# A change to a kernel

A Trainium2 kernel in raw Bass. Each change is traced through the code before it is run; then its result is given, and at the end why.

## The inputs

From the reference program:

~~~python
D_MODEL = 1024
BATCH = 1
SEQ = 512
DEPTH = 1
CHUNK = 64
N_META = 16
SB_HEADS = 4
SB_HEAD_DIM = 64
SB_WIDTH = SB_HEADS * SB_HEAD_DIM
SSM_WIDTH = D_MODEL // 2
SSM_GROUP = 16
SSM_GROUPS = SSM_WIDTH // SSM_GROUP
SSM_STATE = 64
FFN_DIM = ((8 * D_MODEL // 3 + 127) // 128) * 128
CONV_WIDTH = 3
Q_BLOCK = 128
N_BRANCH = 2
IN_WIDTH = 3 * SB_WIDTH + SSM_WIDTH + N_BRANCH * D_MODEL
RMS_EPS = 1e-6
DT_MIN = 1e-3
DT_MAX = 1e-1
A_RE_MAX = -1e-4
kernel_name = "hybrid_stickbreak_s5_convffn"
_drawn_inputs = setup_inputs
def setup_inputs(seed: int = 0) -> dict:
    key = jax.random.key(seed)
    ks = jax.random.split(key, 24)
    f32 = jnp.float32
    nrm = lambda k, shape, s: (jax.random.normal(k, shape, f32) * s).astype(f32)
    n_idx = jnp.arange(SSM_STATE, dtype=f32)
    log_step = jax.random.uniform(ks[8], (DEPTH, SSM_GROUPS), f32,
                                  math.log(DT_MIN), math.log(DT_MAX))
    return {
        "x": nrm(ks[0], (BATCH, SEQ, D_MODEL), 1.0),
        "meta_tokens": nrm(ks[1], (N_META, D_MODEL), 1.0),
        "norm1_g": 1.0 + nrm(ks[2], (DEPTH, D_MODEL), 0.01),
        "w_in": nrm(ks[3], (DEPTH, D_MODEL, IN_WIDTH), D_MODEL ** -0.5),
        "q_norm_g": 1.0 + nrm(ks[4], (DEPTH, SB_HEAD_DIM), 0.01),
        "k_norm_g": 1.0 + nrm(ks[5], (DEPTH, SB_HEAD_DIM), 0.01),
        "ssm_a_re": -0.5 * (1.0 + nrm(ks[6], (DEPTH, SSM_GROUPS, SSM_STATE), 0.01)),
        "ssm_a_im": math.pi * n_idx + nrm(ks[7], (DEPTH, SSM_GROUPS, SSM_STATE), 0.01),
        "ssm_log_step": log_step,
        "ssm_b_re": nrm(ks[9], (DEPTH, SSM_GROUPS, SSM_STATE, SSM_GROUP), (2 * SSM_GROUP) ** -0.5),
        "ssm_b_im": nrm(ks[10], (DEPTH, SSM_GROUPS, SSM_STATE, SSM_GROUP), (2 * SSM_GROUP) ** -0.5),
        "ssm_c_re": nrm(ks[11], (DEPTH, SSM_GROUPS, SSM_GROUP, SSM_STATE), (2 * SSM_STATE) ** -0.5),
        "ssm_c_im": nrm(ks[12], (DEPTH, SSM_GROUPS, SSM_GROUP, SSM_STATE), (2 * SSM_STATE) ** -0.5),
        "ssm_d": nrm(ks[13], (DEPTH, SSM_GROUPS, SSM_GROUP), 1.0),
        "w_glu": nrm(ks[14], (DEPTH, SSM_WIDTH, SSM_WIDTH), SSM_WIDTH ** -0.5),
        "b_glu": nrm(ks[15], (DEPTH, SSM_WIDTH), 0.01),
        "w_attn_proj": nrm(ks[16], (DEPTH, SB_WIDTH, D_MODEL), SB_WIDTH ** -0.5),
        "w_ssm_proj": nrm(ks[17], (DEPTH, SSM_WIDTH, D_MODEL), SSM_WIDTH ** -0.5),
        "w_o": nrm(ks[18], (DEPTH, D_MODEL, D_MODEL), D_MODEL ** -0.5),
        "norm2_g": 1.0 + nrm(ks[19], (DEPTH, D_MODEL), 0.01),
        "w_up": nrm(ks[20], (DEPTH, D_MODEL, 2 * FFN_DIM), D_MODEL ** -0.5),
        "conv_w": nrm(ks[21], (DEPTH, CONV_WIDTH, 2 * FFN_DIM), CONV_WIDTH ** -0.5),
        "conv_b": nrm(ks[22], (DEPTH, 2 * FFN_DIM), 0.01),
        "w_down": nrm(ks[23], (DEPTH, FFN_DIM, D_MODEL), FFN_DIM ** -0.5),
    }
def setup_inputs(seed=0):
    import zlib
    import numpy as np
    out = dict(_drawn_inputs(seed))
    spreads = {}
    factors = {'norm1_g': 8.0,
     'q_norm_g': 8.0,
     'k_norm_g': 8.0,
     'ssm_a_re': 64.0,
     'ssm_a_im': 40.408,
     'ssm_log_step': 40.328,
     'ssm_b_re': 57.776,
     'ssm_b_im': 57.92,
     'ssm_c_re': 57.32,
     'ssm_c_im': 57.576,
     'b_glu': 58.151,
     'norm2_g': 31.598,
     'conv_b': 32.596}
    for name, (base, spread) in spreads.items():
        noise = np.random.default_rng([zlib.crc32(name.encode()), seed]).standard_normal(out[name].shape)
        drawn = base * np.exp(spread * noise) if base else spread * noise
        out[name] = __import__('jax').numpy.asarray(drawn.astype(out[name].dtype))
    for name, factor in factors.items():
        out[name] = (out[name] * factor).astype(out[name].dtype)
    return out
~~~

## The kernel

This version passes the check below. Parts that the changes do not touch are left out, as marked.

~~~python
from contextlib import ExitStack
import concourse.bass as bass
from concourse import mybir
F32 = mybir.dt.float32
F32R = mybir.dt.float32r
BF16 = mybir.dt.bfloat16
ALU = mybir.AluOpType
ACT = mybir.ActivationFunctionType
P = 128
D = 1024
SEQ = 512
META = 16
L = META + SEQ
LATE0 = 12
LL = L - LATE0
HL, HLL = L // 2, LL // 2
KD = D // P
HEADS, DH = 4, 64
SBW = HEADS * DH
SW = 512
GROUPS, GH, ST = 32, 16, 64
KS = SW // P
PAIRS = GROUPS // 2
# ... lines 24 to 29 left out
T8 = 8
NC = L // T8
RP = PAIRS // 4
ROUNDS = 4
UT = 11
# ... lines 35 to 47 left out
 S_T1, S_T2, S_PHI) = range(18)
U_SSM, U_K, U_Q, U_V, U_GATE, U_GLU, U_LAST, U_PROJ, U_WO, U_UP, U_DOWN, U_END = \
# ... lines 50 to 55 stand in the diff
           (1, 0, 0, 256, 528), (2, 0, 1, 256, 528),
           (3, 0, 2, 256, 528), (3, 272, 3, 384, 528), (3, 416, 4, 512, 528))
# ... lines 58 to 68 left out
VALUE_BANK = (0, 0, 0, 4)
STEPS = {0: [("angle", 0)], 1: [("angle", 1)], 2: [("columns", 0), ("angle", 2)],
# ... lines 71 to 83 stand in the diff
         12: [("u_read", 2), ("toep", 1), ("y_write", 0)],
         14: [("u_read", 3), ("toep", 2), ("y_write", 1)],
         16: [("toep", 3), ("y_write", 2)], 18: [("y_write", 3)], 19: [("y_read", 0)]}
WO_FIRST = (6, 3)
GLU_BANKS = (0, 2, 6, 4)
NORM_BANK = (4, 6, 6, 4)
TURN_BANK = (4, 4)
HOUTS = 3
# ... lines 92 to 106 left out
def hybrid_trunk(nc, x, meta_tokens, norm1_g, w_in, q_norm_g, k_norm_g, ssm_a_re, ssm_a_im,
# ... lines 108 to 112 left out
    with ctx:
        def alloc(stack, name, shape, dt=F32):
            return stack.enter_context(nc.sbuf_tensor(name, shape, dt))
        def sb(name, shape, dt=F32):
            return alloc(ctx, name, shape, dt)
        def sem(name):
            return ctx.enter_context(nc.semaphore(name))
        ps = ctx.enter_context(nc.psum_tensor("ps", [P, 8, 512], F32))
        raw = [sb(f"raw{i}", [P, UT * P]) for i in range(2)]
# ... lines 122 to 125 left out
        hT = sb("hT", [P, KD, L])
        ident = sb("ident", [P, P])
# ... lines 128 to 137 left out
        mix = ExitStack()
# ... lines 139 to 142 left out
        HOUT = 2 * RP * (T8 + 1) * GH
        v_at = hout_end - HOUTS * HOUT - 2 * L
        vT = [gates[:, v_at + i * L:v_at + (i + 1) * L] for i in range(2)]
        gate = [gates[:, i * LL:(i + 1) * LL] for i in range(16)]
        qk = ExitStack()
        qT = alloc(qk, "qT", [P, 2, L])
        kT = alloc(qk, "kT", [P, 2, L])
        diag = kT[:].rearrange("p a b -> p (a b)")[:, 0:(NXT + 1) * P]\
            .rearrange("p (i c) -> p i c", c=P)
        qk.close()
        ma = [alloc(mix, f"ma{i}", [P, LL]) for i in range(2)]
# ... lines 154 to 159 stand in the diff
        negtri = alloc(mix, "negtri", [P, P], F32R)
        negones = alloc(mix, "negones", [P, P], F32R)
        ident_bf = alloc(mix, "ident_bf", [P, P], BF16)
        mask = alloc(mix, "mask", [P, P], BF16)
        mask_last = alloc(mix, "mask_last", [P, META], BF16)
        g1 = alloc(mix, "g1", [P, KD])
        early = ExitStack()
        turning = ExitStack()
        uy = alloc(turning, "uy", [P, 2, T8, NC])
        turning.close()
        mod = alloc(early, "mod", [P, 4, RP, NC])
        uc = alloc(early, "uc", [P, 2, 2 * RP, NC])
        given = ExitStack()
        braw = alloc(given, "braw", [P, 2, PAIRS, GH])
        given.close()
# ... lines 175 to 181 stand in the diff
        kern = alloc(early, "kern", [GH, 2 * RP, P])
        toep = alloc(early, "toep", [P, 2 * RP, P])
        xst = alloc(early, "xst", [P, 2, RP, NC])
        skip_i = alloc(early, "skip_i", [GH, GROUPS, GH])
        colc = alloc(early, "colc", [P, P])
        sm = alloc(early, "sm", [P, 18, PAIRS])
        pw = alloc(early, "pw", [P, 2, T8 + 1, PAIRS])
# ... lines 189 to 199 left out
        gh = alloc(under, "gh", [P, KS, L], F32R)
        gl = alloc(under, "gl", [P, KS, L], F32R)
# ... lines 202 to 204 left out
        mh = alloc(scr, "mh", [P, KD, LL], F32R)
        ml = alloc(scr, "ml", [P, KD, LL], F32R)
# ... lines 207 to 238 left out
        unit_done = sem("unit_done")
        drained = sem("drained")
# ... lines 241 to 244 left out
        masks_set = sem("masks_set")
# ... lines 246 to 253 left out
        xt_a = sem("xt_a")
        xt_d = sem("xt_d")
        w_scaled = sem("w_scaled")
# ... lines 257 to 272 left out
        pw_set = sem("pw_set")
        ang_set = sem("ang_set")
        sin_set = sem("sin_set")
# ... lines 276 to 282 stand in the diff
        win_set = sem("win_set")
        kern_set = sem("kern_set")
# ... lines 285 to 292 left out
        y_ps = sem("y_ps")
# ... lines 294 to 327 left out
        gl_set = sem("gl_set")
# ... lines 329 to 334 left out
        mh_set = sem("mh_set")
# ... lines 336 to 359 left out
        pool_link = sem("pool_link")
        def psum2(bank, width, part=slice(0, P)):
            return ps[part, bank:bank + 2, 0:width]
# ... lines 363 to 377 left out
        def map_part(eng, link, r, c, t):
            pr = slice(r * RP, (r + 1) * RP)
            shape = [P, RP, T8 + 1, GH]
            a = [pw[:, i, :, pr].rearrange("p n r -> p r n").unsqueeze(3).broadcast_to(shape)
                 for i in range(2)]
            b = [ct[:, i, pr, :].unsqueeze(2).broadcast_to(shape) for i in range(2)]
            t = t[:, 0:RP * (T8 + 1) * GH].rearrange("p (r n h) -> p r n h", r=RP, h=GH)
            o = hout[r % HOUTS][:, c]
            link(eng.tensor_tensor(o, a[0], b[c], ALU.mult))
            link(eng.tensor_tensor(t, a[1], b[1 - c], ALU.mult))
            link(eng.tensor_tensor(o, o, t, ALU.subtract if c else ALU.add))
        def halves(ap, width):
            return ap.rearrange("p (b c) -> p b c", c=width)
# ... lines 391 to 399 left out
        def both(ap):
            return ap[:, 0], ap[:, 1]
        def cmul(eng, link, o, a, b, t):
            link(eng.tensor_tensor(o[0], a[0], b[0], ALU.mult))
            link(eng.tensor_tensor(t, a[1], b[1], ALU.mult))
            link(eng.tensor_tensor(o[0], o[0], t, ALU.subtract))
            link(eng.tensor_tensor(o[1], a[0], b[1], ALU.mult))
            link(eng.tensor_tensor(t, a[1], b[0], ALU.mult))
            link(eng.tensor_tensor(o[1], o[1], t, ALU.add))
        def move_taps(eng, r):
            eng.wait_ge(kern_set, r + 1)
            if r:
                eng.wait_ge(y_ps, r)
            eng.wait_ge(masks_set, 3)
            for j in range(T8):
                p0 = GH * (T8 - 1 - j)
                eng.dma_start(toep[p0:p0 + GH, :, GH * j:P],
                              kern[:, :, 0:P - GH * j]).then_inc(kern_out[r], 16)
        block = ctx.enter_context(nc.Block())
        @block.sync
        def _(sp):
            def in_cols(c0):
                return w_in[0].rearrange("(k p) c -> p k c", p=P)[:, :, c0:c0 + P]
            def load(slot, parts):
                at = 0
                for src in parts:
                    n = src.shape[1] * src.shape[2]
                    sp.dma_start(raw[slot][:, at:at + n].rearrange("p (k c) -> p k c", c=src.shape[2]),
                                 src).then_inc(raw_in[slot], 16)
# ... lines 429 to 485 left out
            def u_read(r):
                sp.wait_ge(u_out[r], 16)
                if r >= 2:
                    sp.wait_ge(y_ps, r - 1)
                src = u_dram[r * P:(r + 1) * P].rearrange("(g h) j c -> j h g c", h=GH)
                for j in range(T8):
                    p0 = GH * (T8 - 1 - j)
                    sp.dma_start(uc[p0:p0 + GH, r % 2], src[j]).then_inc(u_in[r], 16)
            def toep_move(r):
                move_taps(sp, r)
            def y_write(r):
                sp.wait_ge(yg_set, r + 1)
                dst = y_dram[r * P:(r + 1) * P].rearrange("(g h) j c -> j h g c", h=GH)
                for j in range(T8):
                    sp.dma_start(dst[j], yg[GH * j:GH * (j + 1)]).then_inc(y_out[r], 16)
            def y_read(_):
                for r in range(ROUNDS):
                    sp.wait_ge(y_out[r], 16 * T8)
                sp.wait_ge(st_set, ROUNDS)
                sp.wait_ge(y_ps, ROUNDS)
# ... lines 506 to 508 left out
            for done in range(U_UP - 2):
                if done < U_PLAIN:
                    sp.wait_ge(unit_done, done + 1)
# ... lines 512 to 539 left out
        def _(pool):
# ... lines 541 to 547 left out
            pool.memset(ones[:], 1.0).then_inc(masks_set, 1)
            pool.wait_ge(masks_set, 1)
# ... lines 550 to 554 left out
            pool.memset(pw[:, 1, 0, :], 0.0).then_inc(masks_set, 1)
            pool.wait_ge(masks_set, 2)
            link(pool.memset(chunk[:, 0:1], 0.0))
# ... lines 558 to 567 stand in the diff
                    n *= s
                v = pt[:, 0:n]
# ... lines 570 to 573 left out
                return v.rearrange("p (a b c) -> p a b c", b=shape[1], c=shape[2])
            def plain_weights(unit):
# ... lines 576 to 583 stand in the diff
                link(pool.tensor_tensor(s(o), s(a), s(b), op))
            def small():
# ... lines 586 to 589 left out
                link(pool.tensor_scalar(s(S_COS), s(S_T1), -2.0, 1.0, ALU.mult, ALU.add))
# ... lines 591 to 604 left out
            def powers():
# ... lines 606 to 609 left out
                pool.nop().then_inc(pw_set, 1)
            def b_factor():
                pool.wait_ge(bc_in, 16 * BC_DMAS)
                f = [sm[:, c, :].unsqueeze(2).broadcast_to([P, PAIRS, GH]) for c in (S_FR, S_FI)]
                cmul(pool, link, both(bb), both(braw), f, tmp(PAIRS, GH))
                for g in range(2):
# ... lines 616 to 626 stand in the diff
                     tmp(RP, T8, GH))
                pool.nop().then_inc(g_ready, 1)
            def output_map(r, parts):
                if r >= HOUTS:
                    pool.wait_ge(y_ps, r - HOUTS + 1)
                for c in parts:
                    map_part(pool, link, r, c, pt)
                pool.nop().then_inc(h_pool, 1)
# ... lines 635 to 640 stand in the diff
            input_map(0)
            pool.wait_ge(ct_set, 1)
            pool.wait_ge(xt_ps, 2 * KD)
            output_map(0, (0, 1))
            output_map(1, (0, 1))
# ... lines 646 to 655 stand in the diff
            link(pool.affine_select(out=tri, in_=tri, compare_op=ALU.is_ge, fill=0.0,
                                    base=0, pattern=[[-1, P]], channel_multiplier=1))
            link(pool.tensor_copy(negtri[:], tri))
            link(pool.tensor_copy(ident_bf[:], ident[:]))
# ... lines 660 to 667 left out
            pool.affine_select(out=mask_last[:], in_=mask_last[:], compare_op=ALU.is_gt,
                               fill=NEG, base=first, pattern=[[1, META]],
                               channel_multiplier=-1).then_inc(masks_set, 1)
            pool.wait_ge(masks_set, 4)
            pool.wait_ge(rb_set, 1)
            for k in range(KD):
                pool.tensor_tensor(hT[:, k, :], hT[:, k, :], rb[:], ALU.mult).then_inc(h_raw, 1)
            for m in range(KD):
                pool.wait_ge(m_gated, m + 1)
                pool.tensor_tensor(ma[m % 2][:], ma[m % 2][:], mb[m % 2][:], ALU.add)\
                    .then_inc(m_sum, 1)
            for m in range(KD):
                pool.wait_ge(h_sq, m + 1)
                if m == 0:
                    pool.tensor_copy(acc[:], sqh[0][:]).then_inc(h_acc, 1)
                else:
                    pool.wait_ge(h_acc, m)
                    pool.tensor_tensor(acc[:], acc[:], sqh[m % 2][:], ALU.add).then_inc(h_acc, 1)
            def product(f, s):
                pool.wait_ge(silu_a, f + 1)
                pool.wait_ge(cv_v, f * 2 + 2)
                pool.tensor_tensor(cv[s][:, 1], cv[s][:, 0], cv[s][:, 1], ALU.mult)\
                    .then_inc(act_p, 1)
# ... lines 691 to 694 left out
        def _(act):
            link = linker(act, act_link)
            def split(unit, slot, n):
                act.wait_ge(raw_in[slot], (unit - slot) * 16 + 32)
                if not isinstance(unit, int) or unit >= 2:
                    act.wait_ge(unit_done, unit - 1)
                act.activation(hi[slot][:, 0:n * P], raw[slot][:, 0:n * P], ACT.Copy)\
                    .then_inc(hi_ready, 1)
# ... lines 703 to 730 left out
            def turned_x(part):
                c0, c1 = XPARTS[part]
                for k in range(0, KD, 2):
                    act.wait_ge(xt_ps, part * KD + k + 1)
                    act.activation(hT[:, k, c0:c1], ps[:, x_bank(part, k), 0:c1 - c0], ACT.Copy)\
                        .then_inc(xt_a, 1)
            act.wait_ge(masks_set, 1)
# ... lines 738 to 757 left out
            act.nop().then_inc(hi_ready, U_PLAIN)
            act.wait_ge(xt_a, KD)
            act.wait_ge(xt_d, KD)
# ... lines 761 to 771 left out
            def norm(i):
# ... lines 773 to 788 left out
            def turns(i):
# ... lines 790 to 796 left out
            def prep(r):
                act.wait_ge(g_t, r + 1)
# ... lines 799 to 802 left out
                if r:
                    act.wait_ge(kern_out[r - 1], 16 * T8)
# ... lines 805 to 809 left out
            def turn_v(t):
# ... lines 811 to 814 left out
            def readout(r):
                act.preload_act_table_set("gelu_apprx_tanh_and_others")
                act.wait_ge(y_ps, r + 1)
                if r:
                    act.wait_ge(y_out[r - 1], 16 * T8)
# ... lines 820 to 822 left out
                if r == ROUNDS - 1:
                    act.wait_ge(masks_set, 4)
# ... lines 825 to 828 left out
            def head(h):
# ... lines 830 to 832 left out
                act.activation(k2[h % 2][own, :], kT[own, h // 2], ACT.Copy).then_inc(kh_set, 1)
# ... lines 834 to 836 left out
            def scores(h):
# ... lines 838 to 862 left out
            def suffix(h):
# ... lines 864 to 878 left out
            def values(h):
# ... lines 880 to 892 left out
            def gelu(i):
# ... lines 894 to 899 left out
            steps = {"norm": norm, "prep": prep, "readout": readout, "spread": spread,
# ... lines 901 to 903 left out
            def evacuate(unit):
                if unit < U_HEADS:
                    act.wait_ge(unit_done, unit + 1)
# ... lines 907 to 920 left out
                if is_glu(unit):
                    act.wait_ge(unit_done, unit + 1)
# ... lines 923 to 929 left out
            def glu_hi(unit):
                act.wait_ge(av_ps, HEADS)
                for mm in range(2):
                    m = 2 * (unit - U_GLU) + mm
                    act.wait_ge(glu_val, m + 1)
                    act.activation(sh[:, m], gt[mm][:], ACT.Copy).then_inc(sh_set, 1)
# ... lines 936 to 942 left out
            def tiles_of(unit):
                return 6 if U_PROJ <= unit < U_WO else KD
            for unit in range(U_PROJ):
# ... lines 946 to 950 left out
                split(unit + 2, unit % 2, tiles_of(unit + 2))
                if unit >= U_HEADS:
                    evacuate(unit)
                for name, i in STEPS.get(unit, []):
                    if name in steps:
                        steps[name](i)
                if is_glu(unit):
                    glu_hi(unit)
            def mixed_hi(m):
                act.wait_ge(m_sum, m + 1)
                act.activation(mh[:, m], ma[m % 2][:], ACT.Copy).then_inc(mh_set, 1)
            open_gates(0)
            open_gates(1)
            for m in range(KD):
                unit = U_PROJ + m
                split(unit + 2, unit % 2, tiles_of(unit + 2))
# ... lines 967 to 971 left out
            for m in range(KD):
# ... lines 973 to 980 left out
                act.activation(sqh[m % 2][:], hT[:, m, LATE0:L], ACT.Square).then_inc(h_sq, 1)
# ... lines 982 to 986 left out
            act.activation(rb[:, 0:LL], rb[:, 0:LL], ACT.Exp, scale=-0.5).then_inc(r2_a, 1)
            act.preload_act_table_set("silu_and_others")
            def cast_product(f, s):
                act.wait_ge(act_p, f + 1)
                act.activation(ah[:, bass.ds(f, 1), :].rearrange("p a c -> p (a c)"), cv[s][:, 1],
                               ACT.Copy).then_inc(ah_set, 1)
# ... lines 993 to 1016 left out
            def turned(m, s, stored):
# ... lines 1018 to 1020 left out
                act.activation(yt[s][:], ps[:, 4 + s, :].rearrange("p (t c) -> p t c", c=P),
                               ACT.Copy).then_inc(yt_set, 1)
# ... lines 1023 to 1036 left out
        def _(dve):
            link = linker(dve, dve_link)
            def split(unit, slot, n):
                dve.wait_ge(hi_ready, unit + 1)
                dve.tensor_tensor(lo[slot][:, 0:n * P], raw[slot][:, 0:n * P],
                                  hi[slot][:, 0:n * P].bitcast(F32), ALU.subtract)\
                   .then_inc(lo_ready, 1)
# ... lines 1044 to 1067 left out
            def turned_x(part):
                c0, c1 = XPARTS[part]
                for k in range(1, KD, 2):
                    dve.wait_ge(xt_ps, part * KD + k + 1)
                    dve.tensor_copy(hT[:, k, c0:c1], ps[:, x_bank(part, k), 0:c1 - c0])\
                       .then_inc(xt_d, 1)
# ... lines 1074 to 1097 left out
            dve.tensor_copy(g1[:], ps[:, 0, P:P + KD]).then_inc(g1_set, 1)
# ... lines 1099 to 1112 left out
            dve.nop().then_inc(lo_ready, U_PLAIN)
# ... lines 1114 to 1119 left out
            dve.tensor_tensor(skip_i[:], ident[0:GH, 0:GH].unsqueeze(1)
                              .broadcast_to([GH, GROUPS, GH]),
                              colc[0:GH, ROW_SKIP:ROW_SKIP + GROUPS].unsqueeze(2)
                              .broadcast_to([GH, GROUPS, GH]), ALU.mult)
            for k in range(KD):
# ... lines 1125 to 1136 stand in the diff
            def angle(part):
                ang, n = rot[:, 1], rot[:, 0]
                if part == 0:
                    link(dve.tensor_scalar(s(S_PHI), s(S_TH), float(T8), None, ALU.mult))
# ... lines 1141 to 1144 left out
                    dve.wait_ge(masks_set, 3)
# ... lines 1146 to 1155 left out
            def turns(i):
# ... lines 1157 to 1159 left out
            def columns(i):
# ... lines 1161 to 1172 left out
            def norm(i):
# ... lines 1174 to 1182 left out
            def prep(r):
# ... lines 1184 to 1187 left out
            def state(r):
# ... lines 1189 to 1211 left out
                if r:
                    dve.wait_ge(y_ps, r)
# ... lines 1214 to 1219 left out
                forward(1, ALU.add).then_inc(st_set, 1)
            def turn_v(t):
# ... lines 1222 to 1227 left out
            def readout(r):
# ... lines 1229 to 1242 left out
            def scores(h):
# ... lines 1244 to 1264 left out
                for n, b in enumerate(BANKS):
# ... lines 1266 to 1269 left out
                    dve.scalar_tensor_tensor(aw[:, o], ps[:, 4 + b, 0:BANK_COLS[b]], 0.0,
                                             aw[:, o], ALU.max, ALU.add).then_inc(soft_set, 1)
# ... lines 1272 to 1274 left out
            def suffix(h):
# ... lines 1276 to 1284 left out
            def values(h):
# ... lines 1286 to 1305 left out
            def gelu(i):
                for r in (2 * i, 2 * i + 1):
                    dve.wait_ge(gh_set, r + 1)
                    dve.tensor_tensor(by_chunk(gl[:, r]), token_order(yT[:, r]),
                                      by_chunk(gh[:, r]).bitcast(F32), ALU.subtract)\
                       .then_inc(gl_set, 1)
# ... lines 1312 to 1317 left out
            def glu_lo(unit):
                for mm in range(2):
                    m = 2 * (unit - U_GLU) + mm
                    dve.wait_ge(sh_set, m + 1)
                    dve.tensor_tensor(sl[:, m], gt[mm][:], sh[:, m].bitcast(F32), ALU.subtract)\
                       .then_inc(sl_set, 1)
            def evacuate(unit):
# ... lines 1325 to 1331 stand in the diff
            def tiles_of(unit):
                return 6 if U_PROJ <= unit < U_WO else KD
# ... lines 1334 to 1343 stand in the diff
            def mixed_lo(m):
                dve.wait_ge(mh_set, m + 1)
                dve.tensor_tensor(ml[:, m], ma[m % 2][:], mh[:, m].bitcast(F32), ALU.subtract)\
                   .then_inc(ml_set, 1)
            for m in range(KD):
                unit = U_PROJ + m
                split(unit + 2, unit % 2, tiles_of(unit + 2))
# ... lines 1351 to 1353 left out
                dve.wait_ge(unit_done, unit + 1)
                if m >= 2:
                    dve.wait_ge(m_sum, m - 1)
                    dve.wait_ge(ml_set, m - 1)
                b = 4 - 4 * (m % 2)
                dve.tensor_tensor(halves(ma[m % 2][:], HLL), psum2(b, HLL), halves(gate[m], HLL),
                                  ALU.mult)
                dve.tensor_tensor(halves(mb[m % 2][:], HLL), psum2(b + 2, HLL),
                                  halves(gate[KD + m], HLL), ALU.mult).then_inc(m_gated, 1)
            mixed_lo(KD - 2)
            mixed_lo(KD - 1)
            def z_lo(m):
                dve.wait_ge(zh_set, m + 1)
                dve.scalar_tensor_tensor(xl[:, m, 0:LL], hT[:, m, LATE0:L],
                                         cols[:, COL_N2 + m:COL_N2 + m + 1],
                                         xh[:, m, 0:LL].bitcast(F32), ALU.mult, ALU.subtract)\
                   .then_inc(z_ready, 1)
            dve.wait_ge(h_raw, KD)
            for m in range(KD):
                unit = U_WO + m
                dve.wait_ge(unit_done, unit + 1)
                dve.tensor_tensor(halves(hT[:, m, LATE0:L], HLL), psum2(4 + 2 * (m % 2), HLL),
                                  halves(hT[:, m, LATE0:L], HLL), ALU.add).then_inc(h_set, 1)
# ... lines 1377 to 1387 left out
            newton(rb[:, 0:LL], nv[:], sqh[0][:]).then_inc(r2_set, 1)
            dve.wait_ge(r2_set, 1)
            def product_lo(f, s_):
                dve.wait_ge(ah_set, f + 1)
                at = bass.ds(f, 1)
                dve.tensor_tensor(al[:, at, :].rearrange("p a c -> p (a c)"), cv[s_][:, 1],
                                  ah[:, at, :].bitcast(F32).rearrange("p a c -> p (a c)"),
                                  ALU.subtract).then_inc(al_set, 1)
            def up(f, s_, tiles=KD):
                for part in range(2):
                    dve.wait_ge(unit_done, f * 2 + (U_UP + 1 + part))
                    if part == 0 and not (isinstance(f, int) and f < 2):
                        dve.wait_ge(cv_v, f * 2 - 2)
                    dve.tensor_tensor(halves(ut[s_][:, part], HLL), psum2(4 * s_ + 2 * part, HLL),
                                      halves(rb[:, 0:LL], HLL), ALU.mult).then_inc(up_v, 1)
# ... lines 1403 to 1424 left out
            def down(m, s_):
# ... lines 1426 to 1428 left out
                dve.wait_ge(unit_done, m * 2 + (U_DOWN + 2))
                if not (isinstance(m, int) and m < 2):
                    dve.wait_ge(yt_ps, m - 1)
                dve.tensor_tensor(yo[s_][:], ps[:, s_, :],
                                  hT[:, bass.ds(m, 1), META:L].rearrange("p a c -> p (a c)"),
                                  ALU.add).then_inc(y_add, 1)
# ... lines 1435 to 1442 left out
        def _(pe):
# ... lines 1444 to 1451 left out
            def product(slot, tile0, count, bank, width, pair, col0, ready=None, first=0,
                        stride=1, total=None, seen=0):
                total = count if total is None else total
                for k in range(count):
                    if ready is not None:
                        pe.wait_ge(ready, seen + first + k + 1)
                    ins = three([ps[:, bank + c, 0:width] for c in range(2)],
                                wtile(slot, tile0 + k * stride),
                                lambda a, c: pair[a][:, first + k, col0 + c * width:
                                                     col0 + (c + 1) * width],
                                k == 0, k == count - 1)
                return ins
            def idle_products(n):
                for _ in range(n):
                    pe.matmul(ps[:, 7, :], ones[:], bpair[:, 0].rearrange("p r c -> p (r c)")
                              [:, 0:512], start=True, stop=True)
            pe.wait_ge(masks_set, 2)
            idle_products(2)
            pe.wait_ge(stack_full, 1)
            pe.wait_ge(stk_in, 16 * STK_DMAS)
# ... lines 1472 to 1478 stand in the diff
                    pe.wait_ge(x_scaled_d, 2 + part)
                    pe.wait_ge(x_scaled_a, 1 + part)
                if part == 0 and k == 0:
                    pe.wait_ge(colc_set, 1)
                if part == 1:
                    pe.wait_ge(xt_d if k % 2 else xt_a, k // 2 + 3)
                for i, c0 in mine:
                    n = P if i < NXT else META
# ... lines 1487 to 1495 stand in the diff
                                    (3, 7, P)):
# ... lines 1497 to 1500 left out
            def columns(i):
# ... lines 1502 to 1514 left out
            def norm(i):
# ... lines 1516 to 1522 left out
            def prep(r):
                pe.wait_ge(g_ready, r + 1)
# ... lines 1525 to 1535 stand in the diff
                                        bpair[:, c, r * RP + i, :],
                                        hout[r % HOUTS][:, c, i, 0:T8, :].rearrange("p i h -> p (i h)"),
                                        start=c == 0, stop=c == 1)
                ins.then_inc(k_ps, 1)
            def state(r):
                pe.wait_ge(win_set, r + 1)
                pe.wait_ge(u_in[r], 16 * T8)
# ... lines 1543 to 1550 left out
            def readout(r):
                pe.wait_ge(kern_out[r], 16 * T8)
# ... lines 1553 to 1563 left out
                ins.then_inc(y_ps, 1)
            def group_out(g):
                return ps[:, 6 + g % 2, (g // 2) * NC:(g // 2 + 1) * NC]
            def turn_v(t):
# ... lines 1568 to 1575 left out
            def scores(h):
# ... lines 1577 to 1604 left out
            def suffix(h):
# ... lines 1606 to 1629 left out
            def values(h):
# ... lines 1631 to 1644 left out
            steps = {"spread": spread, "columns": columns,
                     "norm": norm, "prep": prep, "state": state, "readout": readout,
                     "scores": scores, "suffix": suffix, "values": values, "turn_v": turn_v}
            def run(name, i):
                if name == "scores" and i == 0:
                    pe.wait_ge(masks_set, 4)
                bank = {"norm": NORM_BANK, "turn_v": TURN_BANK}.get(name, (0,) * 4)[i]
                if bank == 4 or name in ("prep", "state", "scores") or (name, i) == ("columns", 0):
                    for s_, n in used45 if name != "scores" else ():
                        pe.wait_ge(s_, n)
                if bank == 6 or name in ("spread", "prep", "readout", "scores") \
                        or (name, i) == ("columns", 1):
                    for s_, n in used67:
                        pe.wait_ge(s_, n)
                steps[name](i)
                if name == "spread":
                    used67[:] = [(rb_set, 1)]
                if name == "columns" and i == 0:
                    used45[:] = [(ct_set, 1)]
                if name == "columns" and i == 1:
                    used67[:] = [(cols_set, 1)]
                if name == "norm":
                    (used45 if bank == 4 else used67)[:] = [(ss_v, i + 1)]
                if name == "turn_v":
                    used45[:] = [(vl_set, i + 1)]
                if name == "prep":
                    used45[:] = [(win_set, i + 1)]
                    used67[:] = [(kern_raw, i + 1)]
                if name == "state":
                    used45[:] = [(st_read, i + 1)]
                if name == "readout":
                    used67[:] = [(yg_set, i + 1)]
                if name == "values":
                    used45[:] = [(av_sum, i + 1)] if VALUE_BANK[i] == 4 else []
                    used67[:] = []
                    if VALUE_BANK[i] != 4:
                        used_unit[:] = [(av_sum, i + 1)]
            def left(unit):
# ... lines 1683 to 1685 left out
                    return gate_raw, unit - U_GATE + 1
                if unit < U_GLU:
# ... lines 1688 to 1703 stand in the diff
                pe.wait_ge(lo_ready, unit + 1)
                if unit != U_GLU + 1:
# ... lines 1706 to 1709 left out
                    pe.wait_ge(s_, n)
                used_unit[:] = []
# ... lines 1712 to 1723 stand in the diff
                    width, col0 = (HLL, LATE0) if late else (HL, 0)
                    ins = product(slot, 0, KD, bank, width, x_pair, col0, ready=ready)
                ins.then_inc(unit_done, 1)
                for name, i in STEPS.get(unit, []):
                    if name == "values" and VALUE_BANK[i] != 4:
# ... lines 1729 to 1731 left out
            def attention_part(m):
                pe.wait_ge(lo_ready, U_PROJ + m + 1)
                if m == 0:
                    pe.wait_ge(atl_set, HEADS)
                if m == 0:
                    pe.wait_ge(*left(U_GLU + 1))
                if m >= 2:
                    pe.wait_ge(m_gated, m - 1)
                product(m % 2, 0, 2, 4 - 4 * (m % 2), HLL, (atth, attl), 0)
# ... lines 1741 to 1749 stand in the diff
                attention_part(m)
                space_part(m)
# ... lines 1752 to 1765 left out
            for m in range(2):
                out_part(m, WO_FIRST[m], KD - WO_FIRST[m]).then_inc(unit_done, 1)
            for m in range(2, KD):
                pe.wait_ge(lo_ready, U_WO + m + 1)
                pe.wait_ge(h_set, m - 1)
                out_part(m, 0, KD).then_inc(unit_done, 1)
            def up_unit(f, s, part, ready=None):
# ... lines 1773 to 1775 left out
                product(part, 0, KD, 4 * s + 2 * part, HLL, (xh, xl), 0, ready=ready)\
                    .then_inc(unit_done, 1)
# ... lines 1778 to 1801 left out
            def down(m, s):
# ... lines 1803 to 1806 left out
                for half in range(2):
# ... lines 1808 to 1814 left out
                    ins.then_inc(unit_done, 1)
# ... lines 1816 to 1841 left out
~~~

## The check

Each version is built for the chip and then run in the instruction-level simulator with its race detector on. The run must end, and the outputs must be finite and agree with the reference within bounds. A version can fail by a data race, a semaphore race, a deadlock, NaN or inf, wrong values, a read of memory that it has not written, or a refusal by the build. The simulator fills memory that was never written with NaN and refuses most reads of bytes that still belong to an earlier tile.

## Change 1, to the kernel above

~~~diff
--- before.py
+++ after.py
@@ -50,6 +50,7 @@
     0, 4, 6, 8, 10, 25, 27, 28, 36, 44, 88, 104
 U_PLAIN = 2
 U_HEADS = 17
+U_LATE_LO = 15
 GATE_ORDER = (0, 1, 2, 12, 13, 14, 15, 3, 4, 5, 6, 7, 8, 9, 10, 11)
 KEY0 = (0, 128, 256, 384, 400)
 REGIONS = ((0, 0, 0, 12, 256), (0, 244, 1, 128, 256),
@@ -71,13 +72,13 @@
          3: [("spread", 0), ("turns", 0)], 4: [("columns", 1), ("turns", 1)],
          5: [("norm", 0)], 6: [("norm", 1)],
          7: [("prep", 0)], 8: [("norm", 2)], 9: [("state", 0)],
-         10: [("prep", 1), ("norm", 3), ("out_map", 2)], 11: [("readout", 0), ("state", 1)],
-         12: [("prep", 2), ("turn_v", 0), ("out_map", 3)], 13: [("readout", 1), ("state", 2)],
+         10: [("prep", 1), ("norm", 3)], 11: [("readout", 0), ("state", 1)],
+         12: [("prep", 2), ("turn_v", 0)], 13: [("readout", 1), ("state", 2)],
          14: [("prep", 3), ("turn_v", 1)], 15: [("readout", 2), ("state", 3)],
          16: [("readout", 3)],
          17: [("scores", 0)], 18: [("suffix", 0)], 19: [("values", 0), ("scores", 1)],
          20: [("suffix", 1)], 21: [("values", 1), ("scores", 2), ("gelu", 0)],
-         22: [("suffix", 2), ("gelu", 1)], 23: [("values", 2), ("scores", 3)],
+         22: [("suffix", 2)], 23: [("values", 2), ("scores", 3), ("gelu", 1)],
          24: [("suffix", 3)], 25: [("values", 3)]}
 MOVES = {2: [("u_write", 0)], 3: [("u_write", 1)], 4: [("u_write", 2), ("u_read", 0)],
          5: [("u_write", 3), ("u_read", 1)], 9: [("toep", 0)],
@@ -154,6 +155,9 @@
         mb = [alloc(mix, f"mb{i}", [P, LL]) for i in range(2)]
         pad = alloc(mix, "pad", [P, 4 * (L - LL)])
         v2 = alloc(mix, "v2", [P, 5, HEADS, 2 * DH], F32R)
+        maps = ExitStack()
+        g_two = alloc(maps, "g_two", [P, 2, RP, T8, GH])
+        maps.close()
         atth = alloc(mix, "atth", [P, 2, LL], F32R)
         attl = alloc(mix, "attl", [P, 2, LL], F32R)
         blocks = alloc(mix, "blocks", [P, P])
@@ -175,7 +179,8 @@
         yg = alloc(early, "yg", [P, 2 * RP, NC])
         rot = alloc(early, "rot", [P, 2, PAIRS, NC])
         decay = alloc(early, "decay", [P, PAIRS, NC])
-        g_in = alloc(early, "g_in", [P, 2, RP, T8, GH])
+        g_own = alloc(early, "g_own", [P, 2, RP, T8, GH])
+        g_in = [g_own, g_two]
         win = alloc(early, "win", [P, 2, RP * P])
         hout = [gates[:, hout_end - (HOUTS - i) * HOUT:hout_end - (HOUTS - 1 - i) * HOUT]
                 .rearrange("p (c r n h) -> p c r n h", c=2, r=RP, h=GH) for i in range(HOUTS)]
@@ -276,7 +281,6 @@
         decay_set = sem("decay_set")
         g_ready = sem("g_ready")
         h_pool = sem("h_pool")
-        h_dve = sem("h_dve")
         kern_raw = sem("kern_raw")
         g_t = sem("g_t")
         k_ps = sem("k_ps")
@@ -558,10 +562,6 @@
             for n in (1, 2, 4, 8, 16, 32, 64):
                 w = min(n, NC - n)
                 link(pool.tensor_scalar(chunk[:, n:n + w], chunk[:, 0:w], float(n), None, ALU.add))
-            link(pool.memset(toep[:], 0.0))
-            link(pool.memset(decay[:], 0.0))
-            pool.memset(xst[:], 0.0).then_inc(masks_set, 1)
-            pool.wait_ge(masks_set, 3)
             def tmp(*shape):
                 n = 1
                 for s in shape:
@@ -576,8 +576,7 @@
                 pool.wait_ge(raw_in[unit], 32)
                 for k in range(KD):
                     o = raw[unit][:, k * P:(k + 1) * P]
-                    ins = pool.tensor_scalar(o, o, g1[:, k:k + 1], None, ALU.mult)
-                ins.then_inc(w_scaled, 1)
+                    pool.tensor_scalar(o, o, g1[:, k:k + 1], None, ALU.mult).then_inc(w_scaled, 1)
             def s(i):
                 return sm[:, i, :]
             def tt(o, a, b, op):
@@ -616,11 +615,11 @@
                     part = slice(ST * g, ST * g + ST)
                     link(pool.tensor_copy(bpair[part, :, :, 2 * GH * g:2 * GH * g + GH], bb[part]))
             def input_map(r):
-                if r:
-                    pool.wait_ge(g_t, r)
+                if r >= 2:
+                    pool.wait_ge(g_t, r - 1)
                 pr = slice(r * RP, (r + 1) * RP)
                 shape = [P, RP, T8, GH]
-                cmul(pool, link, both(g_in),
+                cmul(pool, link, both(g_in[r % 2]),
                      [pw[:, c, 0:T8, pr].rearrange("p n r -> p r n").unsqueeze(3)
                       .broadcast_to(shape) for c in range(2)],
                      [bb[:, c, pr, :].unsqueeze(2).broadcast_to(shape) for c in range(2)],
@@ -635,6 +634,10 @@
             pool.wait_ge(g1_set, 1)
             plain_weights(0)
             plain_weights(1)
+            link(pool.memset(toep[:], 0.0))
+            link(pool.memset(decay[:], 0.0))
+            pool.memset(xst[:], 0.0).then_inc(masks_set, 1)
+            pool.wait_ge(masks_set, 3)
             small()
             powers()
             b_factor()
@@ -646,10 +649,10 @@
             pool.tensor_copy(decay[:, :, 1:NC], sm[:, S_D2, :].unsqueeze(2)
                              .broadcast_to([P, PAIRS, NC - 1])).then_inc(decay_set, 1)
             input_map(1)
-            output_map(2, (1,))
+            output_map(2, (0, 1))
             input_map(2)
-            output_map(3, (1,))
             input_map(3)
+            output_map(3, (0, 1))
             tri = pt[:, 0:P]
             link(pool.memset(tri, -1.0))
             link(pool.tensor_copy(negones[:], tri))
@@ -1125,12 +1128,6 @@
                 dve.wait_ge(xh_set, k + 1)
                 dve.scalar_tensor_tensor(xl[:, k], hT[:, k], g1[:, k:k + 1], xh[:, k].bitcast(F32),
                                          ALU.mult, ALU.subtract).then_inc(x_ready, 1)
-            def out_map(r):
-                if r >= HOUTS:
-                    dve.wait_ge(y_ps, r - HOUTS + 1)
-                map_part(dve, link, r, 0, mod_flat)
-                dve.nop().then_inc(h_dve, 1)
-            mod_flat = mod[:].rearrange("p i r c -> p (i r c)")
             def rounded(o, n):
                 link(dve.tensor_scalar(n, o, 1.0 / TWO_PI, ROUND_MAGIC, ALU.mult, ALU.add))
                 link(dve.tensor_scalar(n, n, ROUND_MAGIC, None, ALU.subtract))
@@ -1325,7 +1322,7 @@
                 dve.wait_ge(unit_done, unit + 1)
                 dst, w = unit_tile(unit)
                 dve.tensor_copy(halves(dst, w), psum2(2 * (unit % 2), w)).then_inc(gate_late, 1)
-            steps = {"columns": columns, "out_map": out_map, "angle": angle, "turns": turns,
+            steps = {"columns": columns, "angle": angle, "turns": turns,
                      "norm": norm, "prep": prep, "state": state, "readout": readout,
                      "scores": scores, "suffix": suffix, "values": values, "gelu": gelu,
                      "turn_v": turn_v}
@@ -1334,10 +1331,13 @@
             for unit in range(U_PROJ):
                 if unit >= U_HEADS and is_gate(unit):
                     evacuate(unit)
-                split(unit + 2, unit % 2, tiles_of(unit + 2))
+                if unit != U_LATE_LO:
+                    split(unit + 2, unit % 2, tiles_of(unit + 2))
                 for name, i in STEPS.get(unit, []):
                     if name in steps:
                         steps[name](i)
+                if unit == U_LATE_LO:
+                    split(unit + 2, unit % 2, tiles_of(unit + 2))
                 if is_glu(unit):
                     glu(unit)
                     glu_lo(unit)
@@ -1472,7 +1472,7 @@
             pe.wait_ge(gain_in, 16)
             pe.transpose(ps[:, 0, 0:P], stack[:, 0, :], ident[:])
             pe.transpose(ps[:, 0, P:P + KD], gain[:], ident[0:KD, 0:KD]).then_inc(cols_t, 1)
-            idle_products(2)
+            idle_products(4)
             def turn_x(part, k):
                 mine = ((NXT, 0), (0, META), (1, META + P)) if part == 0 else ((2, 0), (3, P))
                 if k == 0:
@@ -1487,9 +1487,26 @@
                     ins = pe.transpose(ps[:, x_bank(part, k), c0:c0 + n],
                                        xtok[0:n, i, k * P:(k + 1) * P], ident[0:n, 0:n])
                 ins.then_inc(xt_ps, 1)
-            for part in range(2):
+            def plain_half(unit, c):
                 for k in range(KD):
-                    turn_x(part, k)
+                    if c == 0:
+                        pe.wait_ge(w_scaled, KD * unit + k + 1)
+                    ins = pe.matmul(ps[:, 2 * unit + c, 0:HL], raw[unit][:, k * P:(k + 1) * P],
+                                    hT[:, k, c * HL:(c + 1) * HL], start=k == 0, stop=k == KD - 1)
+                if c:
+                    ins.then_inc(unit_done, 1)
+            for k in range(KD):
+                turn_x(0, k)
+            pe.wait_ge(xt_a, KD // 2)
+            pe.wait_ge(xt_d, KD // 2)
+            plain_half(0, 0)
+            for k in range(KD):
+                turn_x(1, k)
+            pe.wait_ge(xt_a, KD)
+            pe.wait_ge(xt_d, KD)
+            plain_half(0, 1)
+            for c in range(2):
+                plain_half(1, c)
             def spread(_):
                 pe.wait_ge(diag_set, 1)
                 for i, bank, c0 in ((NXT, 6, 0), (0, 6, META), (1, 6, META + P), (2, 7, 0),
@@ -1525,11 +1542,9 @@
                 for c in range(2):
                     for i in range(RP):
                         ins = pe.transpose(ps[:, 4 + c, i * P:(i + 1) * P],
-                                           g_in[:, c, i].rearrange("p j h -> p (j h)"), ident[:])
+                                           g_in[r % 2][:, c, i].rearrange("p j h -> p (j h)"), ident[:])
                 ins.then_inc(g_t, 1)
                 pe.wait_ge(h_pool, r + 1)
-                if r >= 2:
-                    pe.wait_ge(h_dve, r - 1)
                 for i in range(RP):
                     for c in range(2):
                         ins = pe.matmul(ps[0:3 * GH, 6, i * P:(i + 1) * P],
@@ -1688,16 +1703,9 @@
                     return gate_late, unit - U_HEADS + 1
                 return glu_sig, 2 * (unit - U_GLU) + 2
             for unit in range(U_PLAIN):
-                pe.wait_ge(w_scaled, unit + 1)
-                for c in range(2):
-                    if unit == 0:
-                        pe.wait_ge(xt_a, (c + 1) * KD // 2)
-                        pe.wait_ge(xt_d, (c + 1) * KD // 2)
-                    for k in range(KD):
-                        ins = pe.matmul(ps[:, 2 * unit + c, 0:HL], raw[unit][:, k * P:(k + 1) * P],
-                                        hT[:, k, c * HL:(c + 1) * HL], start=k == 0,
-                                        stop=k == KD - 1)
-                ins.then_inc(unit_done, 1)
+                for name, i in STEPS.get(unit, []):
+                    if name in steps:
+                        run(name, i)
             for unit in range(U_PLAIN, U_PROJ):
                 slot = unit % 2
                 glu = is_glu(unit)
@@ -1712,12 +1720,12 @@
                 bank = 2 * slot
                 x_pair = (xh, xl)
                 if glu:
-                    pe.wait_ge(gl_set, KS)
                     for mm in range(2):
                         m = 2 * (unit - U_GLU) + mm
                         if m == 3:
                             pe.wait_ge(av_sum, HEADS)
-                        ins = product(slot, mm, KS, GLU_BANKS[m], HL, (gh, gl), 0, stride=2)
+                        ins = product(slot, mm, KS, GLU_BANKS[m], HL, (gh, gl), 0, stride=2,
+                                      ready=gl_set if m == 0 else None)
                 else:
                     ready = x_ready if unit == U_PLAIN else None
                     late = U_Q <= unit < U_V or unit >= U_GATE
@@ -1741,9 +1749,9 @@
             def space_part(m):
                 product(m % 2, 2, KS, 6 - 4 * (m % 2), HLL, (sh, sl), LATE0).then_inc(unit_done, 1)
             attention_part(0)
-            attention_part(1)
             pe.wait_ge(sl_set, KS)
             space_part(0)
+            attention_part(1)
             pe.wait_ge(gate_late, U_GLU - U_HEADS + 1)
             space_part(1)
             for m in range(2, KD):
~~~

### Trace

1. The hunks, in diff order.
 - `U_LATE_LO = 15` is added. STEPS drops `out_map` and moves `("gelu", 1)` from 22 to 23.
 - `g_two` is allocated after `v2` and closed before `atth`.
 - `g_in` becomes the list `[g_own, g_two]`.
 - `h_dve` is removed.
 - Pool: the memsets of `toep`, `decay` and `xst`, with the third `masks_set`, move behind `plain_weights`.
 - Pool: `w_scaled` rises per tile; `input_map` waits `g_t` one round later; maps 2 and 3 are built whole on Pool and reordered.
 - DVE: `out_map` goes; `split(17)` follows the steps of unit 15.
 - PE: four idle products instead of two; plain halves interleave with `turn_x`; prep reads `g_in[r % 2]`.
 - PE: GLU waits on `gl_set` per tile; `space_part(0)` precedes `attention_part(1)`.

2. Space and aliasing of `g_two`. It takes 2·4·8·16·4 = 4096 bytes. `atth` starts at the same address and takes 2·516·4 = 4128 bytes, so `g_two` lies wholly inside it and nothing later moves. `g_own` has the old shape. Is `atth` written while `g_two` is live? `g_two` is last read in prep(3) on PE at unit 14. The attention output for `atth` is produced by values(0) at unit 19, behind PE products that follow that transpose. The left-out lines of values hold the exact wait, but its data come from later PE work.

3. Earlier owners of those bytes. `qT` and `kT` take 8448 bytes; `ma`, `mb` and `pad` take 4128 + 4128 + 192 = 8448, so `v2` and `g_two` lie beyond `kT` and `diag`. `input_map(1)` runs after `pool.wait_ge(xt_ps, 2 * KD)`, so any start-up tile read by the x transposes is finished.

4. Double-buffered `g_in`. Pool writes g_own, g_two, g_own, g_two for r = 0 to 3. r = 1 has no wait and a fresh buffer. r = 2 waits `g_t` 1, meaning prep(0) has read `g_own`; r = 3 waits `g_t` 2, meaning prep(1) has read `g_two`. PE waits `g_ready` r + 1 before reading the same slot. The write-after-read distance is exactly two.

5. `h_pool` without `h_dve`. Pool order is outputs 0 and 1, input 1, output 2, inputs 2 and 3, output 3. Every `output_map` now has parts (0, 1), so `h_pool` r + 1 covers both components of `hout[r % 3]`. Round 3 reuses `hout[0]` after `y_ps` 1, which readout(0) raises after its reads. prep(2) needs `h_pool` 3, and Pool reaches it without waiting on `g_t` or `y_ps`. Input 2 needs `g_t` 1 (unit 7); input 3 needs `g_t` 2 (unit 10); output 3 needs readout(0) (unit 11). prep(3) at unit 14 needs both counts at 4. All the producers are earlier on PE. The temporary `pt` holds 576 words here, as for maps 0 and 1, and its uses are chained by `link`.

6. Moved memsets. `masks_set` still rises 1, 2, 3, 4. `toep` DMAs wait for 3 in `move_taps`, and DVE's `angle` also waits for 3. The third increment now needs `g1_set` and `raw_in`; the PE transposes behind `g1` need only `masks_set` 2 in the printed lines. `decay` is memset before the later `pool.tensor_copy(decay[:, :, 1:NC]`. DVE lines before the `g1` copy are left out.

7. `w_scaled`. Pool makes 8 increments per unit, and PE waits 8·unit + k + 1: 1 to 8 for unit 0, 9 to 16 for unit 1. The c = 1 halves follow those waits on PE. Each core takes Pool instructions in order, so the counts rise in tile order.

8. Interleaved plain halves. `turn_x(0)` fills columns 0, 16 and 144, ending at 272; `plain_half(0, 0)` reads 0 to 264. It waits `xt_a` 4 and `xt_d` 4, all eight evacuations of part 0. `plain_half(0, 1)` waits 8 and 8, so 264 to 528 is present. Does `turn_x(1)` overwrite bank 0, where unit 0's first half sits? `x_bank` is left out. The waits `k // 2 + 3` give 3 for k = 0, so tile 8 waits for tile 4, tile 9 for tile 5, and so on. That is a ring over the upper four banks, which leaves banks 0 to 3 to the plain units.

9. Can PE hang at `plain_half(0, 0)`? It needs `w_scaled` 1, hence `g1_set`. If DVE copied `g1` only after `turned_x(1)`, there would be a cycle with `turn_x(1)`. The first x tile waits `colc_set`, evidently because bank 0 holds the transposed columns. `g1` is read from that same bank, `ps[:, 0, P:P + KD]`, so its copy must also come before tile 0 overwrites it if tile 0 uses bank 0. That places the copy before `turned_x`. The exact DVE order is left out; this remains the least visible place.

10. Counts and idle products. `unit_done` rises after `plain_half(0, 1)` and `plain_half(1, 1)`, giving 1 and 2. The new PE loop over `U_PLAIN` finds only `angle`, which PE's `steps` lacks, so it issues nothing. The two extra idle products write bank 7 and read `ones` and `bpair` at the place where two already did, ahead of the same later PE instructions.

11. `U_LATE_LO`. At unit 15 DVE runs readout(2) and state(3) before `split(17)`. PE reaches those steps with `lo_ready` 16, and unit 16 needs 17, made at DVE's unit 14. Only unit 17 needs 18, so PE never waits on DVE in a loop. `split(17)` still waits `hi_ready` 18, which ACT raises after `unit_done` 16, so slot 1 is free.

12. `gelu(1)` at 23. ACT and DVE share STEPS, so `gh_set` and `gl_set` 3 and 4 arrive at unit 23, before GLU at 25. `product` with `ready=gl_set` waits 1 to 4 for k = 0 to 3, and `gl[:, r]` is indexed by that k. m = 0 is issued first, so the later m need no wait. Did the old whole wait guard banks? It was met before DVE's unit 24 evacuation, so it could not have stood in for `left(24)`.

13. The tail. `attention_part(0)` uses banks 4, 5; `space_part(0)` 6, 7; `attention_part(1)` 0, 1; `space_part(1)` 2, 3. The wait `left(U_GLU + 1)` precedes them all, and `gate_late` 9 still precedes banks 2, 3. `unit_done` order remains 29, then 30. `sl_set` 4 is made at DVE's unit 26, independent of `attention_part(1)`.

14. Weighing. No certain fault appears. The riskiest new access is `plain_half(0, 0)` ahead of `turn_x(1)`, for deadlock through `g1_set` and for bank 0; the printed waits on `xt_a`, `xt_d`, `colc_set` and the ring of four close it as far as can be seen. `g_two` is closed by `pool.wait_ge(g_t, r - 1)`. The forecast is a pass, with deadlock as the residual risk.

Verdict before the run: it passes the check (chance of passing: 85 in 100).

### Result

The version passed the check.

## Why change 1 passed

A near version failed with a data race:

~~~text
RaceCondition: Single-core race (core 0)
WRITE(qT) without proper synchronization with prior op WRITE(mab) which is Pool instruction #106, but this WRITE is only synchronized with Pool instructions through #44.
Prior Instruction I-667 :  PL TensorTensor out=[dt.float32@mab_set:[[1032, 128], [1, 512]]] in=[dt.float32@pw_set+4:[[288, 128], [1, 4], [16, 8], [0, 16]], dt.float32@bb_set+64:[[512, 128], [16, 4], [0, 8], [1, 16]]] op=AluOpType.mult  update:S[pool_link]++1
[cut]
~~~

From that version to this one (the hunks that bear on the fault; 4 others are left out):

~~~diff
--- before.py
+++ after.py
@@ -152,9 +152,11 @@
             .rearrange("p (i c) -> p i c", c=P)
         qk.close()
-        mab = alloc(mix, "mab", [P, 2 * LL])
-        ma = [mab[:, i * LL:(i + 1) * LL] for i in range(2)]
+        ma = [alloc(mix, f"ma{i}", [P, LL]) for i in range(2)]
         mb = [alloc(mix, f"mb{i}", [P, LL]) for i in range(2)]
         pad = alloc(mix, "pad", [P, 4 * (L - LL)])
         v2 = alloc(mix, "v2", [P, 5, HEADS, 2 * DH], F32R)
+        maps = ExitStack()
+        g_two = alloc(maps, "g_two", [P, 2, RP, T8, GH])
+        maps.close()
         atth = alloc(mix, "atth", [P, 2, LL], F32R)
         attl = alloc(mix, "attl", [P, 2, LL], F32R)
@@ -179,6 +181,5 @@
         decay = alloc(early, "decay", [P, PAIRS, NC])
         g_own = alloc(early, "g_own", [P, 2, RP, T8, GH])
-        g_in = [g_own, mab[:, 0:2 * RP * T8 * GH]
-                .rearrange("p (c r j h) -> p c r j h", c=2, r=RP, j=T8)]
+        g_in = [g_own, g_two]
         win = alloc(early, "win", [P, 2, RP * P])
         hout = [gates[:, hout_end - (HOUTS - i) * HOUT:hout_end - (HOUTS - 1 - i) * HOUT]
~~~

The place most easily broken is the second `g_in` buffer, because the `mix` tiles reuse bytes that other tiles own earlier. In the near version it lay in `mab`, the first tile after `qk.close()`, so it started where `qT` does. Its 2·4·8·16·4 = 4096 bytes fall within the 4224 of `qT`.

The message names the pair. The Pool `TensorTensor` writes 512 words of `mab` and reads `bb_set+64`, which is pair 4 (4·16), so it is the first product of `input_map(1)`. The write of `qT` is synchronized with Pool only through #44, while this is #106. The rule is the checker's, from the message: two writes of the same bytes need an ordering.

The line that keeps this version right is `g_two = alloc(maps, "g_two", ...)` after `v2`. `ma`, `mb` and `pad` fill 4128 + 4128 + 192 = 8448 bytes, exactly `qT` plus `kT`, so `g_two` starts past both. It shares bytes with `atth`, 4128 long, filled only after values(0) at unit 19. PE reads `g_two` last in prep(3) at unit 14, an earlier instruction than the products behind `atth`. Reuse across rounds is held by `pool.wait_ge(g_t, r - 1)`. The exact wait before the `atth` write is left out.

On a chip. No chip run of this version is shown, and a pass in the simulator leaves that open.

The trace in hindsight. The forecast was right. Steps 2 and 3 decided it: step 3 counts `ma`, `mb` and `pad` as 8448 bytes and puts `g_two` past `kT`, which is the fact that separates the passing version from the near one. Step 4 closes reuse between rounds.

Step 3 on start-up tiles, step 8 on `x_bank` and step 9 on the place of the `g1` copy rested on left-out lines. The pass settles in the simulator that no deadlock through `g1_set` and no overwrite of bank 0 occurred.

To carry over. When a buffer is doubled by placing it over tiles of another lifetime, add up the bytes to find every owner, earlier or later, and check that each owner's reads and writes are ordered with the reads and writes of the new buffer; here moving past `qT` and `kT` was what mattered.
